# A change to a kernel

A Trainium2 kernel in raw Bass. Each change is traced through the code before it is run; then its result is given, and at the end why.

## The inputs

From the reference program:

~~~python
D_MODEL = 1024
BATCH = 1
SEQ = 512
DEPTH = 2
DEC_BATCH = 8
DEC_SEQ = 16
PAST_LEN = 1024
CHUNK = 64
N_HEADS = 16
HEAD_DIM = D_MODEL // N_HEADS
SB_BLOCK = 128
POOL_WINDOWS = (2, 4, 8, 16)
N_POOL_GROUPS = len(POOL_WINDOWS)
POOL_GROUP = D_MODEL // N_POOL_GROUPS
POOL_MAX = max(POOL_WINDOWS)
D_FF = ((8 * D_MODEL // 3 + 255) // 256) * 256
PLE_DIM = 256
N_POOL = (DEPTH + 1) // 2
N_SB = DEPTH // 2
ALPHA = (2.0 * DEPTH) ** 0.25
BETA = (8.0 * DEPTH) ** -0.25
LN_EPS = 1e-5
SB_SCALE = 1.0 / math.sqrt(HEAD_DIM)
kernel_name = "streaming_pool_stickbreak_hybrid"
_drawn_inputs = setup_inputs
def setup_inputs(seed: int = 0) -> dict:
    key = jax.random.key(seed)
    ks = jax.random.split(key, 20)
    nrm = jax.random.normal
    f32 = jnp.float32
    return {
        "x_prompt": nrm(ks[0], (BATCH, SEQ, D_MODEL), f32),
        "x_sample": nrm(ks[1], (DEC_BATCH, DEC_SEQ, D_MODEL), f32),
        "cache_k": nrm(ks[2], (N_SB, DEC_BATCH, PAST_LEN, N_HEADS, HEAD_DIM), f32),
        "cache_v": nrm(ks[3], (N_SB, DEC_BATCH, PAST_LEN, N_HEADS, HEAD_DIM), f32),
        "state_pool": nrm(ks[4], (N_POOL, DEC_BATCH, POOL_MAX - 1, D_MODEL), f32),
        "p_prompt": nrm(ks[5], (DEPTH, BATCH, SEQ, PLE_DIM), f32),
        "p_sample": nrm(ks[6], (DEPTH, DEC_BATCH, DEC_SEQ, PLE_DIM), f32),
        "ln_g": 1.0 + 0.02 * nrm(ks[7], (DEPTH, 4, D_MODEL), f32),
        "ln_b": 0.02 * nrm(ks[8], (DEPTH, 4, D_MODEL), f32),
        "ffn_w1": nrm(ks[9], (DEPTH, 2, D_MODEL, D_FF), f32) * D_MODEL ** -0.5,
        "ffn_w3": nrm(ks[10], (DEPTH, 2, D_MODEL, D_FF), f32) * D_MODEL ** -0.5,
        "ffn_w2": nrm(ks[11], (DEPTH, 2, D_FF, D_MODEL), f32) * (D_FF ** -0.5 * BETA),
        "pool_w": nrm(ks[12], (N_POOL, N_POOL_GROUPS, POOL_GROUP, POOL_GROUP), f32) * (POOL_GROUP ** -0.5 * BETA),
        "pool_scale": 1.0 + 0.02 * nrm(ks[13], (N_POOL, D_MODEL), f32),
        "sb_w_in": nrm(ks[14], (N_SB, D_MODEL, 3 * D_MODEL), f32) * D_MODEL ** -0.5,
        "sb_w_out": nrm(ks[15], (N_SB, D_MODEL, D_MODEL), f32) * (D_MODEL ** -0.5 * BETA),
        "ple_w_gate": nrm(ks[16], (DEPTH, D_MODEL, D_MODEL), f32) * D_MODEL ** -0.5,
        "ple_b_gate": 0.02 * nrm(ks[17], (DEPTH, D_MODEL), f32),
        "ple_w_proj": nrm(ks[18], (DEPTH, PLE_DIM, D_MODEL), f32) * (PLE_DIM ** -0.5 * BETA),
    }
def setup_inputs(seed=0):
    import zlib
    import numpy as np
    out = dict(_drawn_inputs(seed))
    spreads = {}
    factors = {'pool_scale': 23.673, 'ple_b_gate': 27.28}
    for name, (base, spread) in spreads.items():
        noise = np.random.default_rng([zlib.crc32(name.encode()), seed]).standard_normal(out[name].shape)
        drawn = base * np.exp(spread * noise) if base else spread * noise
        out[name] = __import__('jax').numpy.asarray(drawn.astype(out[name].dtype))
    for name, factor in factors.items():
        out[name] = (out[name] * factor).astype(out[name].dtype)
    return out
~~~

## The kernel

This version passes the check below. Parts that the changes do not touch are left out, as marked.

~~~python
from contextlib import ExitStack
import concourse.bass as bass
from concourse import mybir
P = 128
D_MODEL = 1024
SEQ = 512
DEPTH = 2
DEC_BATCH = 8
DEC_SEQ = 16
PAST = 1024
HEADS = 16
HEAD_DIM = D_MODEL // HEADS
# ... lines 13 to 21 left out
TILES = TOKENS // P
PROMPT_TILES = SEQ // P
# ... lines 24 to 26 left out
PAIRS = HEADS // 2
# ... lines 28 to 38 left out
UNITS = [("p", 0, 0), ("p", 1, 0), ("s", 0), ("p", 0, 1), ("p", 1, 1), ("s", 1), ("p", 0, 2), ("p", 1, 2), ("s", 2),
         ("s", 3)]
NU = len(UNITS)
SAMPLE_AT = [u for u, unit in enumerate(UNITS) if unit[0] == "s"]
TWO_HEADS_AT = [u for u, unit in enumerate(UNITS) if unit[0] == "p" and unit[1] == 0]
PART_AT = (0, 512, 896)
PART_COLS = (512, 384, 512)
# ... lines 46 to 61 stand in the diff
def event_on_act(event):
    return event[2] % 2 == 0 if event[0] == "kT" else event[0] in ON_ACT
# ... lines 64 to 75 stand in the diff
    count = {True: 0, False: 0}
    table = {}
    for k, key in enumerate(order):
        count[event_on_act(key[1])] += 1
        table[key] = (k, count[event_on_act(key[1])])
    return order, table
class Stage:
    def __init__(self, kind, layer, n=0, half=0, ln=None, then="none"):
        self.kind, self.layer, self.n, self.half = kind, layer, n, half
# ... lines 85 to 91 left out
    def order(self):
# ... lines 93 to 96 left out
    def part_at(self, p, i):
        return self.part0 + self.order().index((p, i)) + 1
    def piece_at(self, t):
        return self.piece0 + t + 1
def plan_stages():
    stages = [Stage("load", 0, then="split")]
    for layer in range(DEPTH):
        pool = layer % 2 == 0
        for n in range(2):
            for half in range(2):
                stages.append(Stage("gu", layer, n, half))
                stages.append(Stage("down", layer, n, half))
# ... lines 109 to 119 left out
    for st, before in zip(stages, [None] + stages[:-1]):
        st.part0, st.y0, st.gate0, st.norm0, st.free0, st.u0 = part, y, gate, norm, free, units
        st.prev = before
# ... lines 123 to 126 left out
        if st.kind == "gu":
            st.head = before.then != "none"
# ... lines 129 to 149 left out
def streaming_trunk(nc, x_prompt, x_sample, cache_k, cache_v, state_pool, p_prompt, p_sample, ln_g, ln_b, ffn_w1,
# ... lines 151 to 158 left out
    first_qk = attention.u0
    first_out = out_stage.u0
    event_order, event_at = number_events()
    with ExitStack() as ctx:
        def sb(name, shape, dt=F32):
            return ctx.enter_context(nc.sbuf_tensor(name, shape, dt))
        def sem(name):
            return ctx.enter_context(nc.semaphore(name))
# ... lines 167 to 217 left out
        o_past = place("h", "o_past", [P, 2, P])
# ... lines 219 to 232 left out
        o_t = v_tok
        ps = ctx.enter_context(nc.psum_tensor("ps", [P, 8, 512], F32))
# ... lines 235 to 276 left out
        v_stored = sem("v_stored")
# ... lines 278 to 292 left out
        past_saved = sem("past_saved")
        s_full = sem("s_full")
        wt_done = sem("wt_done")
        pv_done = sem("pv_done")
        ot_act = sem("ot_act")
# ... lines 298 to 362 left out
        for key in load_order:
# ... lines 364 to 369 left out
        for st in stages:
# ... lines 371 to 381 left out
            if st.kind in ("down", "out", "embed", "v"):
                n = {"down": 5, "out": 3, "embed": 3, "v": 3}[st.kind]
                for dh in range(2):
# ... lines 385 to 387 left out
                    last = (v_full, (dh + 1) * TILES) if st.kind == "v" else (acc_full, st.y0 + (dh + 1) * TILES)
# ... lines 389 to 392 left out
        for u in range(n_units):
            since = 0 if u < first_out else first_qk
            before = [k for k in range(since, u) if slot_of(k) == slot_of(u)]
# ... lines 396 to 408 left out
        def cols_of(u):
            return PART_COLS[UNITS[u][2]] if UNITS[u][0] == "p" else 512
        def evacuated(key):
            return (aux_free_act if event_on_act(key[1]) else aux_free_dve, event_at[key][1])
        def attend(pe, split_of, feature_major, out_early):
# ... lines 414 to 420 left out
            def project(i, key):
                m, part = "qk".index(key[0][0]), "AB".index(key[0][1])
                u = first_qk + 2 * i + m
                if part == 0:
                    split_of(u)
                bank = event_bank((i, key))
                feature_major(u, part, bank).then_inc(aux_full, 1)
            def keys_to_tokens(i, key):
                for name in ("kA", "kB"):
                    pe.wait_ge(*evacuated((i, (name,))))
                bank = event_bank((i, key))
                for t in range(PROMPT_TILES) if key[0] == "kt4" else (PROMPT_TILES,):
                    ins = pe.transpose(ps[:, bank, (t % 4) * P:(t % 4 + 1) * P], k_t[i % 2][:, t * P:(t + 1) * P], ident[:])
                ins.then_inc(aux_full, 1)
            def cached_keys(i, key):
                _, su, j = key
                sample = 4 * i + su
                pe.wait_ge(k_loaded[sample % 2], 64 * (sample // 2) + 64)
                bank = event_bank((i, key))
                for kb in range(SB):
                    ins = pe.transpose(ps[:, bank, kb * P:(kb + 1) * P], k_raw[:, sample % 2, j, kb, :], ident[:])
                ins.then_inc(aux_full, 1)
            def own_totals(i, key):
                pe.wait_ge(own_copied, 2 * i + 2)
                bank = event_bank((i, key))
                for b8 in range(DEC_BATCH):
                    g, j = divmod(b8, SB)
                    ins = mm(ps[32 * j:32 * (j + 1), bank, g:g + 1],
                             own_sp[:, b8].rearrange("p h s -> p (h s)"), one[:, 0:1], start=True)
                ins.then_inc(aux_full, 1)
            def transpose_past(i, key):
                pe.wait_ge(past_saved, i + 1)
                bank = event_bank((i, key))
# ... lines 454 to 462 stand in the diff
                if g + two >= 4:
                    pe.wait_ge(wt_done, g + two - 3)
                if UNITS[u][0] == "p":
                    part = UNITS[u][2]
                    if part == 0:
                        for name in ("qA", "qB", "kA", "kB"):
                            pe.wait_ge(*evacuated((i, (name,))))
                    blocks = {0: [(4, 0), (3, P), (2, 2 * P)], 1: [(1, 0)], 2: [(0, 0)]}[part]
                    for n, (kb, at) in enumerate(blocks):
                        stop = TOKENS if kb == 4 else SEQ
                        for h in range(2):
                            rows = slice(HEAD_DIM * h, HEAD_DIM * (h + 1))
                            mm(ps[:, (g + h) % 4, at:at + stop - kb * P], k_t[i % 2][rows, kb * P:(kb + 1) * P],
                               q_t[i % 2][rows, kb * P:stop], start=n == 0)
                    masks = mask_r[:, 0:3, :] if part == 0 else mask_r[:, 1:2, :]
                    for h in range(2):
                        ins = mm(ps[:, (g + h) % 4, 0:(3 if part == 0 else 1) * P], ident_r[:],
# ... lines 480 to 482 left out
                su = UNITS[u][1]
                pe.wait_ge(q_blk_done, 2 * i + 2)
                for j in range(SB):
                    pe.wait_ge(*evacuated((i, ("kT", su, j))))
                for j in range(SB):
                    ins = mm(ps[32 * j:32 * (j + 1), g % 4, :],
                             q_blk[i % 2][:, SB * (su // 2) + j].rearrange("p h s -> p (h s)"),
                             kc_t[:, j].rearrange("p k n -> p (k n)"), start=True)
                ins.then_inc(z_full, 1)
            def suffix(i, u):
                g = NU * i + u
                z = ps[:, g % 4, :]
                if UNITS[u][0] == "p":
                    pe.wait_ge(sp_done, g + 1)
                    _, h, part = UNITS[u]
                    sp = sp_p[:, h, :]
                    at, n = PART_AT[part], PART_COLS[part]
                    ins = mm(z[:, 0:n], neg_tri[:], sp[:, at:at + n])
                    later, lo, hi = {0: (sp[:, P:2 * P], 3 * P, 4 * P), 1: (sp[:, 2 * P:4 * P], P, 3 * P),
                                     2: (sp[:, 4 * P:7 * P], P, 4 * P)}[part]
                    if part:
                        pe.wait_ge(later_sums, 4 * i + 2 * (part - 1) + h + 1)
                    ins = mm(z[:, lo:hi], neg_ones[:], later)
                else:
                    su = UNITS[u][1]
                    pe.wait_ge(w_rows_done, 4 * i + su + 1)
                    for kb in range(SB):
                        ins = pe.transpose(z[:, kb * P:(kb + 1) * P], relu_s[:, su % 2, kb * P:(kb + 1) * P], ident[:])
                ins.then_inc(s_full, 1)
            def values(i, u):
                g = NU * i + u
                pe.wait_ge(wt_done, g + 1)
                if UNITS[u][0] == "s":
                    su = UNITS[u][1]
                    sample = 4 * i + su
                    pe.wait_ge(v_loaded[sample % 2], 64 * (sample // 2) + 64)
                    at = (1 + su // 2) * P
                    w = wt[:, g % 3, :]
                    for kb in range(SB):
                        for j in range(SB):
                            ins = mm(ps[32 * j:32 * (j + 1), 5, at:at + P], w[:, kb * P + 32 * j:kb * P + 32 * (j + 1)],
                                     v_raw[:, sample % 2, j, kb, :])
                    ins.then_inc(pv_done, 1)
                    return
                part = UNITS[u][2]
                if part == 0 and i:
                    pe.wait_ge(ot_act, i)
                    pe.wait_ge(past_saved, i)
                for bank, to, kb, frm, start in {
                        0: ((4, slice(3 * P, 4 * P), 3, slice(P, 2 * P), True),
                            (4, slice(2 * P, 4 * P), 2, slice(2 * P, 4 * P), False),
                            (5, slice(0, P), 4, slice(0, P), True)),
                        1: ((4, slice(P, 4 * P), 1, slice(0, 3 * P), False),),
                        2: ((4, slice(0, 4 * P), 0, slice(0, 4 * P), False),)}[part]:
                    for h in range(2):
                        rows = slice(HEAD_DIM * h, HEAD_DIM * (h + 1))
# ... lines 539 to 577 stand in the diff
            def load_unit(key):
                r = raw_at[key]
                if r >= RAWS:
                    sp.wait_ge(w_split, raw_released(load_order[r - RAWS]))
                if key == "scale":
                    sp.dma_start(scale_row, pool_scale[0:1, :].broadcast_to([P, D_MODEL])).then_inc(scale_loaded, 16)
                    return
# ... lines 585 to 592 left out
            sp.dma_start(x[:, PROMPT_TILES, :], xs).then_inc(x_loaded[PROMPT_TILES], 16)
            for key in load_order[2:raw_at[first_qk]]:
                load_unit(key)
            def sample_slices(su):
                return SB * (su // 2), slice(SB, 2 * SB) if su % 2 == 0 else slice(0, SB)
            def load_keys(sample):
                i, su = divmod(sample, 4)
                slot = sample % 2
                batch, blocks = sample_slices(su)
                if sample >= 2:
                    sp.wait_ge(aux_full, event_at[(sample - 2) // 4, ("kT", (sample - 2) % 4, SB - 1)][0] + 1)
                for j in range(SB):
                    sp.dma_start(k_raw[:, slot, j], kc[:, batch + j, blocks, i * P:(i + 1) * P]).then_inc(k_loaded[slot], 16)
            def load_values(sample):
                i, su = divmod(sample, 4)
                slot = sample % 2
                batch, blocks = sample_slices(su)
                if sample >= 2:
                    sp.wait_ge(pv_done, NU * ((sample - 2) // 4) + SAMPLE_AT[(sample - 2) % 4] + 1)
                for j in range(SB):
                    sp.dma_start(v_raw[:, slot, j], vc[:, batch + j, blocks, i * P:(i + 1) * P]).then_inc(v_loaded[slot], 16)
            for key in load_order[raw_at[first_qk]:raw_at[first_qk] + QK_SLOTS]:
# ... lines 615 to 617 left out
            load_unit(first_qk + QK_SLOTS)
            for sample in range(4 * PAIRS):
                i, su = divmod(sample, 4)
# ... lines 621 to 623 left out
                u = 2 * i + (4 if su == 0 else 5)
                if su in (0, 2) and u < 2 * PAIRS:
                    load_unit(first_qk + u)
                if i == PAIRS - 1 and su == 0:
                    for key in load_order[raw_at[first_out]:raw_at[first_out] + RAWS]:
                        load_unit(key)
            for key in load_order[raw_at[first_out] + RAWS:]:
                load_unit(key)
            last = stages[-1]
            for t in range(TILES):
                sp.wait_ge(x_norm, last.norm0 + t + 1)
# ... lines 635 to 640 left out
        def _(pool):
# ... lines 642 to 708 left out
            for st in stages:
                if st.kind == "pool":
# ... lines 711 to 714 left out
                    pool.wait_ge(x_norm, window.norm0 + PROMPT_TILES)
                    pool.dma_start(new_pool_prompt[0, 0], x[P - PREV:P, PROMPT_TILES - 1, :]).then_inc(rows_stored, 16)
                    pool.wait_ge(x_norm, window.norm0 + TILES)
                    for n in range(DEC_BATCH):
                        lo = (n + 1) * DEC_SEQ - PREV
                        pool.dma_start(new_pool_sample[0, n], x[lo:lo + PREV, PROMPT_TILES, :]).then_inc(pool_stored, 16)
# ... lines 721 to 732 left out
                if st.kind == "v":
# ... lines 734 to 736 left out
                    for n in range(2 * TILES):
# ... lines 738 to 740 left out
                        pool.dma_start(dst.rearrange("p (c f) -> p c f", f=P), v_tok[:, 4 * dh:4 * dh + 4, t, :]
                                       ).then_inc(v_stored, 16)
                if st.kind == "attention":
                    for i in range(PAIRS):
                        pool.wait_ge(*evacuated((i, ("kt4",))))
                        pool.wait_ge(*evacuated((i, ("kt1",))))
                        col = slice(i * P, (i + 1) * P)
                        pool.dma_start(k_out[:, :, col], k_tok[:, 0:PROMPT_TILES, :]).then_inc(k_stored, 16)
                        pool.dma_start(ks_out[:, col], k_tok[:, PROMPT_TILES, :]).then_inc(k_stored, 16)
                        for n, (h, part) in enumerate(((0, 0), (1, 0), (0, 1), (1, 1))):
                            pool.wait_ge(s_full, NU * i + UNITS.index(("p", h, part)) + 1)
# ... lines 752 to 757 left out
                    pool.wait_ge(s_full, NU * PAIRS)
                    load_gb(out_stage)
                    pool.wait_ge(v_stored, 32 * TILES)
# ... lines 761 to 768 left out
        def _(se):
            done = [0]
            def cvt_to(limit):
                while done[0] < min(limit, n_units):
                    u = done[0]
                    if u in pool_units:
                        se.wait_ge(w_scaled, pool_units.index(u) + 1)
                    else:
                        se.wait_ge(w_loaded[raw_slot(u)], load_count[u])
                    if slot_before[u] is not None:
                        se.wait_ge(*freed[slot_before[u]])
                    elif u == first_out + QK_SLOTS:
                        se.wait_ge(z_full, NU * PAIRS)
                    elif u >= first_out:
                        se.wait_ge(pv_done, NU * PAIRS)
                        se.wait_ge(k_stored, 32 * PAIRS)
                    se.activation(ring[:, slot_of(u), 0, 0:cols_in(u)], raw[:, raw_slot(u), 0:cols_in(u)],
                                  ACT.Copy).then_inc(w_hi_done, 1)
                    done[0] += 1
# ... lines 788 to 795 left out
            def hi(st, t):
# ... lines 797 to 801 left out
                se.activation(xt_hi[:, :, t * P:(t + 1) * P],
                              ps[:, bank:bank + 2, :].rearrange("p b (c t) -> p (b c) t", t=P), ACT.Copy).then_inc(piece_hi, 1)
            def p_hi_of(st, c):
# ... lines 805 to 807 left out
                se.activation(p_hi[:, c, :], ps[:, bank:bank + 2, :].rearrange("p b n -> p (b n)")[:, 0:TOKENS],
                              ACT.Copy).then_inc(piece_hi, 1)
            def evacuate_event(key):
                i, event = key
                if not event_on_act(event):
                    return
                k = event_at[key][0]
                src = ps[:, 6 + k % 2, :]
                name = event[0]
                if name == "kt4" and i:
                    se.wait_ge(k_stored, 32 * i)
                se.wait_ge(aux_full, k + 1)
                if name == "kT":
                    se.activation(kc_t[:, event[2]], src.rearrange("p (t n) -> p t n", n=P), ACT.Copy).then_inc(aux_free_act, 1)
                elif name == "kt4":
                    se.activation(k_tok[:, 0:PROMPT_TILES, :], src.rearrange("p (t n) -> p t n", n=P),
                                  ACT.Copy).then_inc(aux_free_act, 1)
                else:
                    dst = {"qA": q_t, "kA": k_t, "kB": k_t}[name][i % 2]
                    cols = PART["AB".index(name[1])]
                    se.activation(dst[:, cols], src[:, 0:cols.stop - cols.start], ACT.Copy,
                                  scale=SCALE if name == "qA" else 1.0).then_inc(aux_free_act, 1)
            def attend_act():
                def exp_ln(g):
                    n = cols_of(g % NU)
                    e = e_buf[:, g % 2, 0:n]
                    se.wait_ge(na_done, g + 1)
                    se.activation(e, e, ACT.Exp).then_inc(el_done, 1)
                    se.wait_ge(el_done, 2 * g + 1)
                    se.activation(e, e, ACT.Ln, bias=1.0).then_inc(el_done, 1)
                def sample_rows(i, u):
                    su = UNITS[u][1]
                    se.wait_ge(arg_done, 4 * i + su + 1)
                    se.activation(relu_s[:, su % 2, :], relu_s[:, su % 2, :], ACT.Exp).then_inc(w_rows_done, 1)
                def weights(g):
                    se.wait_ge(s_full, g + 1)
                    if g >= 3:
                        se.wait_ge(pv_done, g - 2)
                    n = cols_of(g % NU)
                    func = ACT.Exp if UNITS[g % NU][0] == "p" else ACT.Copy
                    se.activation(wt[:, g % 3, 0:n], ps[:, g % 4, 0:n], func).then_inc(wt_done, 1)
                def split_o(c):
# ... lines 850 to 891 stand in the diff
                if st.kind == "load":
                    cvt_to(2)
                    for t in range(3):
                        hi(st, t)
                    cvt_to(4)
                if st.kind == "gu":
                    if st.head:
                        se.preload_act_table(ACT.Silu)
                    last_of = {}
                    for n, (p, i) in enumerate(st.order(), st.part0 + 1):
# ... lines 902 to 905 left out
                        se.activation(act[:, PART[p]], ps[:, 2 * ((n - 1) % 2), 0:PART[p].stop - PART[p].start],
# ... lines 907 to 911 left out
                        se.activation(h_hi[:, i, PART[p]], act[:, PART[p]], ACT.Copy).then_inc(h_hi_done, 1)
# ... lines 913 to 919 left out
                if st.kind in ("down", "out"):
                    m = st.per_dh
                    if st.kind == "out":
                        cvt_to(st.u0 + RING)
# ... lines 924 to 938 left out
                if st.kind == "embed":
# ... lines 940 to 947 left out
                    cvt_to(st.u0 + st.per_dh)
# ... lines 949 to 971 left out
                if st.kind == "v":
                    for n in range(2 * TILES):
                        dh, t = divmod(n, TILES)
                        se.wait_ge(v_full, n + 1)
                        se.activation(v_tok[:, 4 * dh:4 * dh + 4, t, :],
                                      ps[:, n % 4, :].rearrange("p (c f) -> p c f", f=P), ACT.Copy).then_inc(v_done, 1)
# ... lines 978 to 988 left out
        def _(ve):
# ... lines 990 to 995 left out
            def cvt_to(limit):
                while done[0] < min(limit, n_units):
                    u = done[0]
                    n = cols_in(u)
                    if u in pool_units:
                        ve.wait_ge(scale_loaded, 16)
                        ve.wait_ge(w_loaded[raw_slot(u)], load_count[u])
                        ve.tensor_tensor(raw[:, raw_slot(u), :], raw[:, raw_slot(u), :], scale_row,
                                         ALU.mult).then_inc(w_scaled, 1)
                    ve.wait_ge(w_hi_done, u + 1)
                    ve.tensor_tensor(ring[:, slot_of(u), 1, 0:n], raw[:, raw_slot(u), 0:n],
                                     ring[:, slot_of(u), 0, 0:n].bitcast(F32), ALU.subtract).then_inc(w_split, 1)
                    done[0] += 1
# ... lines 1009 to 1019 left out
            def evacuate(st, n):
# ... lines 1021 to 1023 left out
                if st.kind == "embed":
                    ve.wait_ge(e_sig, st.gate0 + n + 1)
                    e = e_act[:, n % 2, :]
                    ve.tensor_tensor(e, e, ps[:, 2 * (n % 2) + 1, :], ALU.mult).then_inc(e_prod, 1)
                    ve.wait_ge(e_prod, st.gate0 + n + 1)
                    ve.scalar_tensor_tensor(dst, dst, ALPHA, e, ALU.mult, ALU.add).then_inc(x_upd, 1)
                elif st.kind == "down" and st.half == 1:
                    ve.tensor_tensor(dst, dst, ps[:, n % 4, :], ALU.add).then_inc(x_upd, 1)
                else:
                    ve.scalar_tensor_tensor(dst, dst, ALPHA, ps[:, n % 4, :], ALU.mult, ALU.add).then_inc(x_upd, 1)
# ... lines 1034 to 1055 left out
            def evacuate_event(key):
                i, event = key
# ... lines 1058 to 1065 left out
                if name == "kT":
                    ve.tensor_copy(kc_t[:, event[2]], src.rearrange("p (t n) -> p t n", n=P)).then_inc(aux_free_dve, 1)
                elif name == "kt1":
                    ve.tensor_copy(k_tok[:, PROMPT_TILES, :], src[:, 0:P]).then_inc(aux_free_dve, 1)
# ... lines 1070 to 1083 left out
                else:
                    ve.wait_ge(past_saved, i + 1)
                    for h in range(2):
                        rows = slice(HEAD_DIM * h, HEAD_DIM * (h + 1))
                        dst = o_t[rows, i, PROMPT_TILES, :].rearrange("p (b s) -> p b s", s=DEC_SEQ)
                        past = src[rows, 0:2 * P].rearrange("p (b h s) -> p b h s", h=2, s=DEC_SEQ)[:, :, h, :]
                        ve.tensor_tensor(dst, dst, past, ALU.add).then_inc(ot_dve if h == 0 else aux_free_dve, 1)
            def attend_dve():
                def neg_abs(g):
                    n = cols_of(g % NU)
                    ve.wait_ge(z_full, g + 1)
                    if g >= 2:
                        ve.wait_ge(sp_done, g - 1)
                    ve.tensor_scalar(e_buf[:, g % 2, 0:n].bitcast(I32), ps[:, g % 4, 0:n].bitcast(I32), SIGN, None,
                                     ALU.bitwise_or).then_inc(na_done, 1)
                    if UNITS[g % NU][0] == "s":
                        sample = 4 * (g // NU) + UNITS[g % NU][1]
                        if sample >= 2:
                            ve.wait_ge(s_full, NU * ((sample - 2) // 4) + SAMPLE_AT[(sample - 2) % 4] + 1)
                        ve.tensor_scalar(relu_s[:, sample % 2, :], ps[:, g % 4, :], 0.0, None,
                                         ALU.max).then_inc(relu_done, 1)
                def softplus(i, u):
                    g = NU * i + u
                    n = cols_of(u)
                    ve.wait_ge(el_done, 2 * g + 2)
                    at = PART_AT[UNITS[u][2]]
                    dst = sp_p[:, UNITS[u][1], at:at + n]
                    ve.scalar_tensor_tensor(dst, ps[:, g % 4, 0:n], 0.0, e_buf[:, g % 2, 0:n],
                                            ALU.max, ALU.add).then_inc(sp_done, 1)
                    if u == 1:
                        ve.wait_ge(sp_done, g + 1)
                        for h in range(2):
                            ve.tensor_copy(own_sp[:, :, h, :],
                                           sp_p[:, h, 0:P].rearrange("p (b s) -> p b s", s=DEC_SEQ)
                                           ).then_inc(own_copied, 1)
                def sample_sums(i, u):
                    g = NU * i + u
                    su = UNITS[u][1]
                    slot = su % 2
                    ve.wait_ge(el_done, 2 * g + 2)
                    ve.wait_ge(relu_done, 4 * i + su + 1)
                    if su == 0:
                        ve.wait_ge(*evacuated((i, ("tot",))))
                    if 4 * i + su:
                        ve.wait_ge(arg_done, 4 * i + su)
                    start = s_sum[:, 0, 0:1] if slot else total[:, su // 2:su // 2 + 1]
                    ve.tensor_tensor_scan(s_sum[:, slot, ::-1], e_buf[:, g % 2, ::-1], relu_s[:, slot, ::-1], start,
                                          ALU.add, ALU.add).then_inc(sp_done, 1)
                    ve.wait_ge(sp_done, g + 1)
                    ve.tensor_tensor(relu_s[:, slot, :], ps[:, g % 4, :], s_sum[:, slot, :],
                                     ALU.subtract).then_inc(arg_done, 1)
                def split_o(c):
# ... lines 1136 to 1165 stand in the diff
            ve.wait_ge(const_step, 5)
            ve.tensor_copy(ident_r[:], ident[:])
            ve.tensor_copy(mask_r[:], mask_f[:]).then_inc(const_r, 1)
            for st in stages:
                prev = st.prev
                if st.kind == "load":
                    cvt_to(2)
                    for t in range(3):
                        low(st, t)
                    cvt_to(4)
                if st.kind == "gu":
                    if st.head:
                        low(prev, 3)
                    for n, (p, i) in enumerate(st.order(), st.part0 + 1):
                        ve.wait_ge(act_done, n)
                        ve.wait_ge(up_full, n)
                        ve.scalar_tensor_tensor(act[:, PART[p]], act[:, PART[p]], 0.5,
                                                ps[:, 2 * ((n - 1) % 2) + 1, 0:PART[p].stop - PART[p].start],
# ... lines 1184 to 1195 left out
                if st.kind in ("down", "out"):
                    m = st.per_dh
                    if st.kind == "out":
                        cvt_to(st.u0 + RING)
# ... lines 1200 to 1291 left out
        def _(pe):
# ... lines 1293 to 1310 left out
            def out_early(n):
                pe.wait_ge(wt_done, NU * PAIRS - 3 + n)
                for c in range(DC - 1):
                    pe.wait_ge(o_lo_done, c + 1)
                    if c % 2 == 0:
                        split_of(out_stage.u0 + c // 2)
                    token_major(n % 4, xt_hi, xt_lo, c, n, out_stage.u0 + c // 2, (c % 2) * DH, c == 0, False)
# ... lines 1318 to 1536 left out
~~~

## The check

Each version is built for the chip and then run in the instruction-level simulator with its race detector on. The run must end, and the outputs must be finite and agree with the reference within bounds. A version can fail by a data race, a semaphore race, a deadlock, NaN or inf, wrong values, a read of memory that it has not written, or a refusal by the build. The simulator fills memory that was never written with NaN and refuses most reads of bytes that still belong to an earlier tile.

## Change 1, to the kernel above

~~~diff
--- before.py
+++ after.py
@@ -46,16 +46,16 @@
 SB = 4
 QK_SLOTS = 3
 STEP_EVENTS = {
-    0: [("kT", 0, 0), ("kT", 0, 1)],
-    1: [("kT", 0, 2), ("kT", 0, 3)],
-    2: [("tot",), ("qA",)],
-    3: [("kT", 1, 0), ("kT", 1, 1)],
-    4: [("kT", 1, 2), ("kT", 1, 3)],
-    5: [("past",), ("qB",)],
-    6: [("kT", 2, 0), ("kT", 2, 1)],
-    7: [("kT", 2, 2), ("kT", 2, 3), ("kA",)],
+    0: [("kT", 0, 2), ("kT", 0, 3)],
+    1: [("qA",)],
+    2: [("kT", 1, 0), ("kT", 1, 1), ("tot",)],
+    3: [("kT", 1, 2), ("kT", 1, 3)],
+    4: [("qB",)],
+    5: [("kT", 2, 0), ("kT", 2, 1), ("past",)],
+    6: [("kT", 2, 2), ("kT", 2, 3)],
+    7: [("kA",)],
     8: [("kT", 3, 0), ("kT", 3, 1), ("kB",), ("kT", 3, 2), ("kT", 3, 3)],
-    9: [("kt4",), ("kt1",)],
+    9: [("kT", 0, 0), ("kT", 0, 1), ("kt4",), ("kt1",)],
 }
 OF_NEXT = ("qA", "qB", "kA", "kB", "kt4", "kt1")
 ON_ACT = ("qA", "kA", "kB", "kt4")
@@ -64,12 +64,13 @@
 def events_of(i, u):
     out = []
     for event in STEP_EVENTS.get(u, []):
-        owner = i + 1 if event[0] in OF_NEXT else i - 1 if event[0] == "past" else i
+        ahead = event[0] in OF_NEXT or u == 9
+        owner = i + 1 if ahead else i - 1 if event[0] == "past" else i
         if 0 <= owner < PAIRS:
             out.append((owner, event))
     return out
 def number_events():
-    order = [(0, (name,)) for name in OF_NEXT]
+    order = [(0, event) for event in [("qA",), ("qB",), ("kA",), ("kB",)] + STEP_EVENTS[9]]
     for i in range(PAIRS + 1):
         for u in range(NU):
             order += events_of(i, u)
@@ -454,9 +455,6 @@
                 for g in range(2):
                     ins = pe.transpose(ps[:, bank, g * P:(1 + g) * P], o_past[:, g, :], ident[:])
                 ins.then_inc(aux_full, 1)
-            def event(i, key):
-                {"q": project, "k": cached_keys if key[0] == "kT" else keys_to_tokens if key[0][1] == "t" else project,
-                 "t": own_totals, "p": transpose_past}[key[0][0]](i, key)
             def scores(i, u):
                 g = NU * i + u
                 two = u in TWO_HEADS_AT
@@ -539,39 +537,77 @@
                         ins = mm(ps[rows, bank, to], v_tok[:, i, kb, rows], wt[:, (g - 1 + h) % 3, frm], start=start)
                 ins.then_inc(pv_done, 2)
             pe.wait_ge(v_done, 2 * TILES)
-            for name in OF_NEXT:
-                event(0, (name,))
-            for i in range(PAIRS + 1):
-                for u in range(NU if i < PAIRS else 5):
-                    events = events_of(i, u)
-                    if i < PAIRS and not (u and u - 1 in TWO_HEADS_AT):
-                        scores(i, u)
-                    late = [e for e in events if e[1][0] != "kT"]
-                    if u != 8:
-                        for owner, key in events:
-                            if key[0] == "kT":
-                                event(owner, key)
-                    else:
-                        for owner, key in events[0:2]:
-                            event(owner, key)
-                    behind = (i, u - 2) if u >= 2 else (i - 1, u - 2 + NU)
-                    if 0 <= behind[0] < PAIRS:
-                        suffix(*behind)
-                    if u == 2 and i < PAIRS:
-                        event(i, ("tot",))
-                    behind = (i, u - 4) if u >= 4 else (i - 1, u - 4 + NU)
-                    if 0 <= behind[0] < PAIRS and behind[1] not in TWO_HEADS_AT:
-                        values(*behind)
-                    for owner, key in late:
-                        if key[0] != "tot":
-                            event(owner, key)
-                    if u == 8:
-                        for owner, key in events[-2:]:
-                            if key[0] == "kT" and i < PAIRS:
-                                event(owner, key)
-                    if i == PAIRS and u < 4:
-                        out_early(u)
-            event(PAIRS - 1, ("past",))
+            def turn_keys(i, su, half):
+                for j in (2 * half, 2 * half + 1):
+                    cached_keys(i, ("kT", su, j))
+            for name in OF_NEXT[0:4]:
+                project(0, (name,))
+            turn_keys(0, 0, 0)
+            keys_to_tokens(0, ("kt4",))
+            keys_to_tokens(0, ("kt1",))
+            for i in range(PAIRS):
+                follows = i + 1 < PAIRS
+                scores(i, 0)
+                turn_keys(i, 0, 1)
+                if i:
+                    suffix(i - 1, 8)
+                    values(i - 1, 7)
+                    suffix(i - 1, 9)
+                if follows:
+                    project(i + 1, ("qA",))
+                scores(i, 2)
+                suffix(i, 0)
+                turn_keys(i, 1, 0)
+                if i:
+                    values(i - 1, 8)
+                own_totals(i, ("tot",))
+                scores(i, 3)
+                turn_keys(i, 1, 1)
+                suffix(i, 1)
+                if i:
+                    values(i - 1, 9)
+                suffix(i, 2)
+                values(i, 1)
+                if follows:
+                    project(i + 1, ("qB",))
+                scores(i, 5)
+                suffix(i, 3)
+                turn_keys(i, 2, 0)
+                if i:
+                    transpose_past(i - 1, ("past",))
+                scores(i, 6)
+                turn_keys(i, 2, 1)
+                suffix(i, 4)
+                values(i, 2)
+                suffix(i, 5)
+                values(i, 4)
+                if follows:
+                    project(i + 1, ("kA",))
+                scores(i, 8)
+                turn_keys(i, 3, 0)
+                suffix(i, 6)
+                if follows:
+                    project(i + 1, ("kB",))
+                turn_keys(i, 3, 1)
+                suffix(i, 7)
+                scores(i, 9)
+                if follows:
+                    turn_keys(i + 1, 0, 0)
+                values(i, 5)
+                if follows:
+                    keys_to_tokens(i + 1, ("kt4",))
+                    keys_to_tokens(i + 1, ("kt1",))
+            last = PAIRS - 1
+            suffix(last, 8)
+            values(last, 7)
+            out_early(0)
+            suffix(last, 9)
+            values(last, 8)
+            out_early(1)
+            values(last, 9)
+            out_early(2)
+            transpose_past(last, ("past",))
+            out_early(3)
         block = ctx.enter_context(nc.Block())
         @block.sync
         def _(sp):
@@ -850,42 +886,97 @@
                     se.wait_ge(ot_dve, c + 1)
                     se.wait_ge(*evacuated((c, ("past",))))
                     se.activation(xt_hi[:, c, :], o_t[:, c].rearrange("p t n -> p (t n)"), ACT.Copy).then_inc(o_hi_done, 1)
-                for name in OF_NEXT:
+                def turned(i, su, half):
+                    evacuate_event((i, ("kT", su, 2 * half)))
+                def save_prompt(i):
+                    if i == 0:
+                        se.wait_ge(v_stored, 32 * TILES)
+                    se.wait_ge(pv_done, NU * i + 8)
+                    se.activation(o_t[:, i, 0:PROMPT_TILES, :].rearrange("p t n -> p (t n)"), ps[:, 4, :],
+                                  ACT.Copy).then_inc(ot_act, 1)
+                def save_samples(i):
+                    se.wait_ge(pv_done, NU * (i + 1))
+                    se.activation(o_past[:, :, :], ps[:, 5, P:3 * P].rearrange("p (g n) -> p g n", g=2), ACT.Copy)
+                    se.activation(o_t[:, i, PROMPT_TILES, :], ps[:, 5, 0:P], ACT.Copy).then_inc(past_saved, 1)
+                for name in OF_NEXT[0:4]:
                     evacuate_event((0, (name,)))
-                for i in range(PAIRS + 1):
-                    for u in range(NU if i < PAIRS else 5):
-                        g = NU * i + u
-                        if i < PAIRS:
-                            exp_ln(g)
-                        for key in events_of(i, u):
-                            evacuate_event(key)
-                        before = (i, u - 1) if u else (i - 1, NU - 1)
-                        if 0 <= before[0] < PAIRS and UNITS[before[1]][0] == "s":
-                            sample_rows(*before)
-                        if 2 <= g < NU * PAIRS + 2:
-                            weights(g - 2)
-                        if u == 2 and i:
-                            if i == 1:
-                                se.wait_ge(v_stored, 32 * TILES)
-                            se.wait_ge(pv_done, NU * (i - 1) + 8)
-                            se.activation(o_t[:, i - 1, 0:PROMPT_TILES, :].rearrange("p t n -> p (t n)"), ps[:, 4, :],
-                                          ACT.Copy).then_inc(ot_act, 1)
-                        if u == 4 and i:
-                            se.wait_ge(pv_done, NU * i)
-                            se.activation(o_past[:, :, :], ps[:, 5, P:3 * P].rearrange("p (g n) -> p g n", g=2), ACT.Copy)
-                            se.activation(o_t[:, i - 1, PROMPT_TILES, :], ps[:, 5, 0:P], ACT.Copy).then_inc(past_saved, 1)
-                        if i < PAIRS - 1 and u == 1:
-                            cvt_to(first_qk + 2 * i + 4)
-                        if i < PAIRS - 2 and u == 6:
-                            cvt_to(first_qk + 2 * i + 5)
-                        if i == PAIRS - 1 and u in (1, 2, 3):
-                            split_o(2 * u - 2)
-                            split_o(2 * u - 1)
-                        if i == PAIRS - 1 and u == 6:
-                            split_o(6)
-                            cvt_to(first_out + 3)
-                        if i == PAIRS and u == 0:
-                            cvt_to(first_out + 4)
+                turned(0, 0, 0)
+                evacuate_event((0, ("kt4",)))
+                for i in range(PAIRS):
+                    g = NU * i
+                    follows = i + 1 < PAIRS
+                    last = not follows
+                    exp_ln(g)
+                    if i:
+                        sample_rows(i - 1, 9)
+                    turned(i, 0, 1)
+                    if i:
+                        weights(g - 2)
+                    exp_ln(g + 1)
+                    if i:
+                        weights(g - 1)
+                    if i < PAIRS - 2:
+                        cvt_to(first_qk + 2 * i + 4)
+                    if follows:
+                        evacuate_event((i + 1, ("qA",)))
+                    if i:
+                        save_prompt(i - 1)
+                    exp_ln(g + 2)
+                    weights(g)
+                    turned(i, 1, 0)
+                    exp_ln(g + 3)
+                    sample_rows(i, 2)
+                    turned(i, 1, 1)
+                    weights(g + 1)
+                    if i:
+                        save_samples(i - 1)
+                    exp_ln(g + 4)
+                    weights(g + 2)
+                    if follows:
+                        evacuate_event((i + 1, ("qB",)))
+                    exp_ln(g + 5)
+                    weights(g + 3)
+                    turned(i, 2, 0)
+                    if i < PAIRS - 2:
+                        cvt_to(first_qk + 2 * i + 5)
+                    if last:
+                        split_o(0)
+                        split_o(1)
+                    exp_ln(g + 6)
+                    sample_rows(i, 5)
+                    turned(i, 2, 1)
+                    weights(g + 4)
+                    if last:
+                        split_o(2)
+                        split_o(3)
+                    exp_ln(g + 7)
+                    weights(g + 5)
+                    if follows:
+                        evacuate_event((i + 1, ("kA",)))
+                    if last:
+                        split_o(4)
+                        split_o(5)
+                        cvt_to(first_out + 3)
+                    exp_ln(g + 8)
+                    turned(i, 3, 0)
+                    weights(g + 6)
+                    if follows:
+                        evacuate_event((i + 1, ("kB",)))
+                    if last:
+                        split_o(6)
+                    turned(i, 3, 1)
+                    weights(g + 7)
+                    exp_ln(g + 9)
+                    sample_rows(i, 8)
+                    if follows:
+                        turned(i + 1, 0, 0)
+                        evacuate_event((i + 1, ("kt4",)))
+                cvt_to(first_out + 4)
+                weights(NU * PAIRS - 2)
+                save_prompt(PAIRS - 1)
+                sample_rows(PAIRS - 1, 9)
+                weights(NU * PAIRS - 1)
+                save_samples(PAIRS - 1)
                 split_o(PAIRS - 1)
             for st in stages:
                 prev = st.prev
@@ -1136,30 +1227,64 @@
                     ve.wait_ge(o_hi_done, c + 1)
                     ve.tensor_tensor(xt_lo[:, c, :], o_t[:, c].rearrange("p t n -> p (t n)"), xt_hi[:, c, :].bitcast(F32),
                                      ALU.subtract).then_inc(o_lo_done, 1)
-                for name in OF_NEXT:
-                    evacuate_event((0, (name,)))
-                neg_abs(0)
+                def turned(i, su, half):
+                    evacuate_event((i, ("kT", su, 2 * half + 1)))
+                evacuate_event((0, ("qB",)))
+                turned(0, 0, 0)
+                evacuate_event((0, ("kt1",)))
                 for i in range(PAIRS):
-                    for u in range(NU):
-                        g = NU * i + u
-                        for key in events_of(i, u):
-                            evacuate_event(key)
-                        if g + 1 < NU * PAIRS:
-                            neg_abs(g + 1)
-                        if UNITS[u][0] == "p":
-                            softplus(i, u)
-                        else:
-                            sample_sums(i, u)
-                        if i < PAIRS - 1 and u == 1:
-                            cvt_to(first_qk + 2 * i + 4)
-                        if i < PAIRS - 2 and u == 6:
-                            cvt_to(first_qk + 2 * i + 5)
-                        if i == PAIRS - 1 and u in (1, 2, 3):
-                            split_o(2 * u - 2)
-                            split_o(2 * u - 1)
-                        if i == PAIRS - 1 and u == 6:
-                            split_o(6)
-                            cvt_to(first_out + 3)
+                    g = NU * i
+                    follows = i + 1 < PAIRS
+                    last = not follows
+                    neg_abs(g)
+                    neg_abs(g + 1)
+                    turned(i, 0, 1)
+                    softplus(i, 0)
+                    softplus(i, 1)
+                    if i < PAIRS - 2:
+                        cvt_to(first_qk + 2 * i + 4)
+                    neg_abs(g + 2)
+                    turned(i, 1, 0)
+                    evacuate_event((i, ("tot",)))
+                    neg_abs(g + 3)
+                    sample_sums(i, 2)
+                    neg_abs(g + 4)
+                    turned(i, 1, 1)
+                    softplus(i, 3)
+                    softplus(i, 4)
+                    if follows:
+                        evacuate_event((i + 1, ("qB",)))
+                    neg_abs(g + 5)
+                    turned(i, 2, 0)
+                    if i:
+                        evacuate_event((i - 1, ("past",)))
+                    sample_sums(i, 5)
+                    if i < PAIRS - 2:
+                        cvt_to(first_qk + 2 * i + 5)
+                    if last:
+                        split_o(0)
+                        split_o(1)
+                    neg_abs(g + 6)
+                    neg_abs(g + 7)
+                    turned(i, 2, 1)
+                    softplus(i, 6)
+                    softplus(i, 7)
+                    if last:
+                        for c in range(2, 6):
+                            split_o(c)
+                        cvt_to(first_out + 3)
+                    neg_abs(g + 8)
+                    turned(i, 3, 0)
+                    sample_sums(i, 8)
+                    if last:
+                        split_o(6)
+                    turned(i, 3, 1)
+                    neg_abs(g + 9)
+                    if follows:
+                        turned(i + 1, 0, 0)
+                    sample_sums(i, 9)
+                    if follows:
+                        evacuate_event((i + 1, ("kt1",)))
                 cvt_to(first_out + 4)
                 evacuate_event((PAIRS - 1, ("past",)))
                 split_o(PAIRS - 1)
~~~

### Trace

1. Hunks in order.
 - `STEP_EVENTS`: auxiliary events move between steps; `kT 0 0` and `kT 0 1` go to step 9 of the previous pair. Touches PSUM banks 6 and 7, `aux_full`, `aux_free_act`, `aux_free_dve`.
 - `events_of`, `number_events`: step 9 belongs to pair i+1; the prologue becomes qA, qB, kA, kB, kT00, kT01, kt4, kt1.
 - PE: `event` is deleted and the loop becomes a written-out order. Touches banks 0-3 (`z`), 4-5 (values), 6-7, `kc_t`, `z_full`, `s_full`, `pv_done`.
 - ACT: written-out order with `turned`, `save_prompt`, `save_samples`; the `cvt_to` calls get new conditions. Touches `wt`, `relu_s`, `o_t`, `o_past`, ring weights.
 - DVE: written-out order, `cvt_to` conditions altered as on ACT.

2. Does the PE issue events in the numbered order? Numbers within pair i: kT02, kT03, qA', kT10, kT11, tot, kT12, kT13, qB', kT20, kT21, past(i-1), kT22, kT23, kA', kT30, kT31, kB', kT32, kT33, kT00', kT01', kt4', kt1' (a prime marks pair i+1). The PE calls give `turn_keys(i, 0, 1)`, `project` qA, `turn_keys(i, 1, 0)`, `own_totals`, `turn_keys(i, 1, 1)`, qB, `turn_keys(i, 2, 0)`, `transpose_past(i - 1)`, `turn_keys(i, 2, 1)`, kA, `turn_keys(i, 3, 0)`, kB, `turn_keys(i, 3, 1)`, `turn_keys(i + 1, 0, 0)`, kt4, kt1. These agree. For i = 8 only `past` of pair 7 survives `0 <= owner < PAIRS`, and the PE issues it in its tail.

3. Do the evacuation counts agree per engine? ACT owns even kT, qA, kA, kB, kt4. Its calls give kT02, qA', kT10, kT12, kT20, kT22, kA', kT30, kB', kT32, kT00', kt4'; its qB call returns at `if not event_on_act(event)`. DVE gives kT03, kT11, tot, kT13, qB', kT21, past, kT23, kT31, kT33, kT01', kt1'. Both follow the table, so every `event_at` count is met by its own event.

4. Can `kc_t` be overwritten while scores read it? An evacuation waits for `aux_full` k+1, raised by a transpose the PE issues later than the scores of the former sample: `scores(i, 2)` precedes `turn_keys(i, 1, 0)`, `scores(i, 5)` precedes `turn_keys(i, 2, 0)`, `scores(i, 8)` precedes `turn_keys(i, 3, 0)`, and `scores(i, 9)` precedes `turn_keys(i + 1, 0, 0)`. The Trainium skill's TensorE page says matmuls start and complete in program order, so the transpose's increment covers the earlier read. Closed.

5. Are the counted sequences kept? Suffixes run 8, 9 of i-1, then 0 to 7; `s_full` counts in g order. Values run 7, 8, 9 of i-1, then 1, 2, 4, 5, with increments 2, 1, 1, 2, 1, 2, 1. `weights` runs g-2, g-1, g, up to g+7, one per unit. `exp_ln` runs g to g+9. No gap.

6. Does the first part of a middle trip, i = 3 (g = 30), run? `scores(3, 0)` needs `wt_done` 28, that is weights 0 to 27; weights(27) is the last weights call of ACT's pair 2. It needs `pv_done` 25, reached by `values(2, 4)`. `suffix(2, 9)` needs `w_rows_done` 12 from `sample_rows(2, 9)`, issued by ACT after `exp_ln(30)`, which needs `neg_abs(30)` and `z_full` 31. The PE has issued those scores. No cycle here.

7. Are projection weights converted in time? `project(i, key)` uses unit `u = first_qk + 2 * i + m`, with m = 1 for k, and at part A calls `split_of(u)`. The conversion is made by ACT (`w_hi_done`) and DVE (`w_split`) in `cvt_to(limit)`, which stops at `done[0] < limit`, so unit u needs a limit of at least u+1.
 - Removed: `if i < PAIRS - 1 and u == 1: cvt_to(first_qk + 2 * i + 4)`. Removed as well: `if i < PAIRS - 2 and u == 6: cvt_to(first_qk + 2 * i + 5)`.
 - Added, on both engines: `if i < PAIRS - 2: cvt_to(first_qk + 2 * i + 4)`, and later the +5 call under the same condition.
 PAIRS = 16 // 2 = 8, so the first call's range shrinks from i = 0..6 to i = 0..5.

8. Limits by hand, as offsets from `first_qk`. i = 0: 4, then 5. i = 3: 10, then 11. i = 5: 14, then 15. i = 6: formerly 16, now neither call. i = 7: `cvt_to(first_out + 3)`. After pair 5, units through offset 14 are done, the q weights of pair 7. Offset 15, the k weights of pair 7, is requested first in pair 7.

9. Who reads offset 15? In pair 6, `follows` is 7 < 8, true, so the PE issues `project(7, ("kA",))`: 2 * 7 + 1 = 15. This comes after `values(6, 4)` and before `scores(6, 8)`. Could an earlier stage have converted it? `load_unit(first_qk + u)` for u = 15 is issued by sync only at sample 22 (i = 5, su = 2, u = 2 * 5 + 5), behind loads of pair 5 samples, and `cvt_to` waits `w_loaded[raw_slot(u)]`. Conversion before attention would therefore wait on a load from inside attention, and with `QK_SLOTS = 3` the slot would still be in use. The printed attention orders of both engines hold no other `cvt_to` reaching 16 before pair 7. The body of `split_of` is left out; its name, argument and place before each first read make it the wait for `w_split`.

10. Following the stall in pair 6. The PE stops in `split_of(first_qk + 15)`.
 - ACT does weights(g+5), with `s_full` from `suffix(6, 5)` and `pv_done` g+3 available from `values(6, 2)`, then `evacuate_event((7, ("kA",)))`, which waits `aux_full` for a projection the PE has not issued. ACT's next `cvt_to` is in its pair 7 program, behind this wait.
 - DVE finishes `softplus(6, 7)` and goes to `neg_abs(g + 8)`, waiting `z_full` g+9. That increment comes from `scores(6, 8)`, behind the PE's stall. DVE's `cvt_to(first_out + 3)` also lies in pair 7.
 PE waits for DVE's subtraction, and ACT and DVE both wait for the PE. Increments already made cannot satisfy any of the three waits.

11. Could sync or pool break it? Sync loads only raw weights and cached keys and values; pool stores and waits on `s_full` or evacuations. Neither raises `w_split`. The cycle is independent of timing.

12. Remaining places. `save_prompt(i)` waits `pv_done` NU*i + 8, one count within the two-count increment of `values(i, 7)` that ends at NU*i + 8 (2+1+2+1+2 = 8); exact. `values(i, 1)` at part 0 waits `ot_act` i and `past_saved` i. ACT's `save_samples(i - 1)` waits `pv_done` NU*i from `values(i - 1, 9)`, issued before it. No loop there. The tail, `out_early(0)` with `wt_done` 77, has weights(76) from pair 7. Clean.

13. Weighing: event numbering, bank turns and value counts hold, and pairs 0 to 5 flow. The lost limit of 16 in pair 6 leaves pair 7's k weights unconverted while PE, ACT and DVE each wait in a ring. It is met on every schedule, before the last pair's outputs exist. The expected failure is a deadlock in pair 6.

Verdict before the run: it deadlocks (chance of passing: 4 in 100).

### Result

The version deadlocked.

~~~text
DeadlockException: Deadlock detected!
simulate(): machine quiescent with 9 timeline(s) still parked — deadlock:
  Core 0: PE waits for DVE, DVE waits for PE.
  Core 0: PE is stuck at I-20562 (EventSemaphore, just before kernel.py:1419): w_split (Sem113) is 239 and must be >= 240. DVE I-6998 (TensorTensor, kernel.py:1097) would add 1, but comes 65 instructions after I-6883, where DVE is stuck; 86 more instructions would add to it.
  Core 0: DVE is stuck at I-6883 (EventSemaphore, just before kernel.py:1188): z_full (Sem157) is 68 and must be >= 69. PE I-20596 (Matmult, kernel.py:416) would add 1, but comes 31 instructions after I-20562, where PE is stuck; 8 more instructions would add to it.
  Core 0: PL is stuck at I-1317 (EventSemaphore, just before kernel.py:784): aux_free_act (Sem153) is 83 and must be >= 89. ACT I-3639 (Activation, kernel.py:864) would add 1, but ACT is stuck at it; 12 more instructions would add to it.
  Core 0: SP is stuck at I-851 (DMACopy, kernel.py:649): pv_done (Sem169) is 65 and must be >= 66. PE I-20693 (Matmult, kernel.py:416) would add 1, but comes 113 instructions after I-20562, where PE is stuck; 10 more instructions would add to it.
  Core 0: ACT is stuck at I-3639 (Activation, kernel.py:864): aux_full (Sem152) is 165 and must be >= 166. PE I-20586 (Matmult, kernel.py:1419) would 
~~~

## Trying a fix

Steps 7 to 10 found it: the PE's `w_split` 239 of 240 is offset 15, DVE's `z_full` 68 of 69 is `neg_abs(68)`, ACT's `aux_full` 165 of 166 is kA. ACT's line is cut. Both engines need limit 16 in pair 6, before kA.

~~~diff
--- before.py
+++ after.py
@@ -916,5 +916,5 @@
                     if i:
                         weights(g - 1)
-                    if i < PAIRS - 2:
+                    if follows:
                         cvt_to(first_qk + 2 * i + 4)
                     if follows:
@@ -1242,5 +1242,5 @@
                     softplus(i, 0)
                     softplus(i, 1)
-                    if i < PAIRS - 2:
+                    if follows:
                         cvt_to(first_qk + 2 * i + 4)
                     neg_abs(g + 2)
~~~

At i = 6 both engines now convert offset 15. Its load belongs to sample 22, and its ring slot last held offset 12, whose projection ran in pair 5. The later limits 2 * i + 5 end rightly at 15. Pair 7 and the tail have not run yet: the `split_o` calls, the output weights and `out_early` could hide a second fault, but their printed waits trace through without a cycle. Chance of passing: 86 in 100.

The patched version passed the check.

The run confirms that the cycle is gone and that pair 7 and the tail, `split_o` and `out_early` included, finish with correct outputs; the patched version was not run on a chip. The patch cures the fault on both engines and gives up nothing of the new order. The two hunks were not tested singly. That offset 12 held the same ring slot is a guess, since `slot_of` is left out.

## Why change 1 failed

The rule comes from the code: a wait needs an increment that can be reached before that wait passes. The increment may stand behind the wait neither on its own engine nor through the waits of other engines. Before the change, the guard `i < PAIRS - 1` on the first `cvt_to` took in pair 6, whose projections still serve a following pair; `if follows:` gives that range back. A chip would hang too (not run); the Trainium skill's hang page lists unsatisfiable semaphore waits as a cause.

The trace in hindsight. The trace's forecast was right, by the right cause. Steps 7 to 10 decided it.

Step 11, "Sync loads only raw weights and cached keys and values": printed sync code also loads `x` and `scale_row`. Pool does more than the step says too: it calls `load_gb(out_stage)` and waits on `x_norm` and `v_stored`. None of these raises `w_split`.

Step 9 inferred the left-out body of `split_of`; the message settles it by naming `w_split` as PE's wait. The left-out stages before attention are settled likewise: the count shows that nothing earlier converted the unit.

To carry over. When a loop is rewritten as a fixed schedule with merged guards, compute the last trip of each conversion's limit and compare it with the highest unit that the consumer reads before the next conversion call.
